# A change to a kernel

A Trainium2 kernel in raw Bass. Each change is traced through the code before it is run; then its result is given, and at the end why.

## The inputs

From the reference program:

~~~python
D_MODEL = 1024
BATCH = 1
SEQ = 512
DEPTH = 2
DEC_BATCH = 8
DEC_SEQ = 1
PAST_LEN = 4096
PAGE_SIZE = 128
N_MIXERS = 2
N_A_LAYERS = (DEPTH + 1) // 2
N_B_LAYERS = DEPTH // 2
D_CONV = D_MODEL
CONV_A_W = 3
D_RNN = D_MODEL
N_RG_BLOCKS = 8
RG_BLOCK = D_RNN // N_RG_BLOCKS
CONV_B_W = 4
RG_C = 8.0
N_GROUPS = 4
EXP_PER_GROUP = 8
N_EXPERTS = N_GROUPS * EXP_PER_GROUP
TOP_K = 2
D_EXPERT = 512
MOE_BLOCK = 128
ALPHA = (2.0 * DEPTH) ** 0.25
BETA = (8.0 * DEPTH) ** -0.25
LN_EPS = 1e-5
kernel_name = "hybrid_shortconv_rglru_hmoe_step"
~~~

The reference program's inputs, by name, type and shape:

~~~text
x_prompt: float32 [1, 512, 1024]
x_sample: float32 [8, 1, 1024]
state_conv_a: float32 [1, 8, 2, 1024]
state_conv_b: float32 [1, 8, 3, 1024]
state_h: float32 [1, 8, 1024]
a_w_in: float32 [1, 1024, 3072]
a_conv_w: float32 [1, 3, 1024]
a_w_out: float32 [1, 1024, 1024]
b_w_in: float32 [1, 1024, 2048]
b_conv_w: float32 [1, 4, 1024]
b_conv_b: float32 [1, 1024]
b_gate_a_w: float32 [1, 8, 128, 128]
b_gate_a_b: float32 [1, 1024]
b_gate_x_w: float32 [1, 8, 128, 128]
b_gate_x_b: float32 [1, 1024]
b_lambda: float32 [1, 1024]
b_w_out: float32 [1, 1024, 1024]
ln1_g: float32 [2, 1024]
ln1_b: float32 [2, 1024]
ln2_g: float32 [2, 1024]
ln2_b: float32 [2, 1024]
moe_w_group: float32 [2, 1024, 4]
moe_w_expert: float32 [2, 1024, 32]
moe_w_gate: float32 [2, 32, 1024, 512]
moe_w_up: float32 [2, 32, 1024, 512]
moe_w_down: float32 [2, 32, 512, 1024]
~~~

## The kernel

This version passes the check below. Parts that the changes do not touch are left out, as marked.

~~~python
from contextlib import ExitStack
import concourse.bass as bass
from concourse import mybir
F32 = mybir.dt.float32
BF16 = mybir.dt.bfloat16
I32 = mybir.dt.int32
ALU = mybir.AluOpType
ACT = mybir.ActivationFunctionType
AX = mybir.AxisListType.X
P = 128
D = 1024
KT = D // P
SEQ = 512
DEC = 8
T = SEQ + DEC
TT = 104
NT = T // TT
LAST = SEQ - (NT - 1) * TT
HALF = T // 2
DEPTH = 2
# ... lines 21 to 25 left out
GROUPS = 4
EPG = 8
NE = GROUPS * EPG
TOPK = 2
FE = 512
FT = FE // P
FH = FE // 2
ROWS = 64
CAP = 48
OVER = T * TOPK // CAP
NBLK = NE + OVER
MAXQ = -(-T // CAP) - 1
RING = 9
# ... lines 39 to 44 stand in the diff
R_SB = R_WA + WA
R_H = R_SB + DEC * (WB - 1)
R_WB = R_H + DEC
R_BB = R_WB + WB
# ... lines 49 to 55 stand in the diff
POS_OUT = (POS_IN[0] + U_IN[0], POS_IN[1] + U_IN[1])
POS_EXP = (POS_OUT[0] + U_OUT, POS_OUT[1] + U_OUT)
UNROLL = 3
# ... lines 59 to 62 left out
PAIR = (0, 1, 2, 3, 0, 1, 2, 0)
NC = GROUPS + NE
TRIPS = (NE - HEAD - 1) // UNROLL
TAIL = range(HEAD + TRIPS * UNROLL, NE)
def ring_slot(pos):
    return pos % RING
# ... lines 69 to 78 left out
def build(nc, a, outs):
    y_prompt, y_sample, na_p, na_s, nb_p, nb_s, nh_p, nh_s = outs
    with ExitStack() as ctx:
        def sb(name, shape, dt=F32):
            return ctx.enter_context(nc.sbuf_tensor(name, shape, dt))
        def sem(name):
            return ctx.enter_context(nc.semaphore(name))
# ... lines 86 to 99 stand in the diff
        new_cols = sb("new_cols", [P, KT, 20])
        before = sb("before", [TT, TT], BF16)
        ones = sb("ones", [TT, TT], BF16)
# ... lines 103 to 116 stand in the diff
        xT = A[:, :].rearrange("p (k t) -> p k t", k=KT)
        hT = Bt[:, :].rearrange("p (k t) -> p k t", k=KT)
        xtok = C[:TT, 0:NT * D].rearrange("p (i d) -> p i d", i=NT)
# ... lines 120 to 133 stand in the diff
            for s in shape[1:]:
# ... lines 135 to 142 left out
        lg = route([TT, NT, NC])
        gl, el = lg[:, :, :GROUPS], lg[:, :, GROUPS:]
# ... lines 145 to 150 stand in the diff
        s5 = route([TT, 16, NT])
        ohtok = route([TT, TOPK, NT, NE])
# ... lines 153 to 158 left out
        rowhot = route([TT, TOPK * NT, CAP])
        rowover = route([TT, TOPK * NT, CAP])
# ... lines 161 to 170 stand in the diff
        hidT = C[:, 5 * D + FH:5 * D + FH + FT * ROWS]
        yo = [A[:, 3 * D + KT * ROWS:4 * D], Bt[:, 7 * 512:8 * 512], C[:, 5 * D + 512:6 * D]]
# ... lines 173 to 180 stand in the diff
        act_c = sem("act_c")
# ... lines 182 to 184 left out
        loaded = sems("loaded", RING)
        first_in = sems("first_in", 2)
        freed = sem("freed")
        L = range(DEPTH)
# ... lines 189 to 206 left out
        gb_in = sem("gb_in")
# ... lines 208 to 212 left out
        xn_done = sem("xn_done")
        x1_out = sem("x1_out")
        mean_ok = sem("mean_ok")
        sq2_ok = sem("sq2_ok")
# ... lines 217 to 220 left out
        final_out = sem("final_out")
        g_mul = [sem(f"g_mul{l}") for l in L]
        v_mul = [sem(f"v_mul{l}") for l in L]
# ... lines 224 to 229 stand in the diff
        gex_ok = sem("gex_ok")
# ... lines 231 to 234 left out
        hot_ok = sem("hot_ok")
        idx_mm = sem("idx_mm")
        idx_ok = [sem(f"idx_ok{l}") for l in L]
# ... lines 238 to 245 left out
        y_act = [sem(f"y_act{l}") for l in L]
        h_mm = [sem(f"h_mm{l}") for l in L]
        h_sb = [sem(f"h_sb{l}") for l in L]
        y_out = sems("y_out", UNROLL)
        v_cur = [sem(f"v_cur{l}") for l in L]
# ... lines 251 to 257 left out
        v_y = [sem(f"v_y{l}") for l in L]
        v_ya = [sem(f"v_ya{l}") for l in L]
# ... lines 260 to 269 stand in the diff
        gates = [a["moe_w_gate"][l].rearrange("e (p k) f -> e p (k f)", k=KT) for l in L]
        ups = [a["moe_w_up"][l].rearrange("e (p k) f -> e p (k f)", k=KT) for l in L]
# ... lines 272 to 277 stand in the diff
        block = ctx.enter_context(nc.Block())
        @block.sync
        def _(sp):
            def room(pos, off=0):
                if pos >= RING:
                    sp.wait_ge(freed, pos - RING + 1 + off)
            def expert(l, pos, e, off=0):
                for u, w in enumerate((gates, ups, downs)):
# ... lines 286 to 288 left out
                    sp.dma_start(out, w[l][e]).then_inc(loaded[s], 16)
            def input_unit0(c):
# ... lines 291 to 296 stand in the diff
            def input_unit1(m):
                pos = POS_IN[1] + m
                room(pos)
                for j in range(2):
                    out = ring[:, ring_slot(pos), :].rearrange("p (k j q) -> p k j q", k=KT, j=2)
                    sp.dma_start(out[:, :, j, :], w_in1[:, :, j, m, :]).then_inc(loaded[ring_slot(pos)], 16)
# ... lines 303 to 306 left out
            sp.dma_start(xtok[:LAST, NT - 1, :], a["x_prompt"][0, SEQ - LAST:, :]).then_inc(x_in[NT - 1], 16)
# ... lines 308 to 310 left out
            for l in L:
                if l == 0:
                    for c in range(1, KT):
# ... lines 314 to 325 stand in the diff
                    out = ring[:, ring_slot(pos), :].rearrange("p (k n) -> p k n", k=KT // 2)
                    sp.dma_start(out, w_out[l][:, u * KT // 2:(u + 1) * KT // 2, :]).then_inc(loaded[ring_slot(pos)], 16)
# ... lines 328 to 333 stand in the diff
                    for j in range(UNROLL):
                        expert(l, POS_EXP[l] + 3 * (HEAD + j), i * UNROLL + (HEAD + j), i * (3 * UNROLL))
                for e in TAIL:
                    expert(l, POS_EXP[l] + 3 * e, e)
                sp.wait_ge(idx_ok[l], 2)
                n_over = sp.value_load(over_i[0:1, OVER:OVER + 1], min_val=0, max_val=OVER)
                with sp.If(n_over > 0):
                    sp.wait_ge(y_mm[l], NE)
                    with sp.Fori(0, n_over) as o:
                        sp.wait_ge(v_y[l], o + 1)
                        e = sp.value_load(over_i[0:1, bass.ds(o, 1)], min_val=0, max_val=NE - 1)
                        for u, w in enumerate((gates, ups, downs)):
                            out = ring[:, u, :] if u < 2 else ring[:, u, :].rearrange("p (m n) -> p m n", m=FT)
# ... lines 347 to 352 stand in the diff
            def step(ins):
                n[0] += 1
# ... lines 355 to 361 stand in the diff
            pool.affine_select(out=before[:, :], in_=before[:, :], compare_op=ALU.is_gt, fill=0.0,
                               base=0, pattern=[[1, TT]], channel_multiplier=-1).then_inc(consts, 1)
            pool.memset(ones[:, :], 1.0).then_inc(consts, 1)
            pool.memset(half_neg[:, :], -0.5).then_inc(consts, 1)
            pool.memset(ones_f[:, :], 1.0).then_inc(consts, 1)
            pool.memset(wr[:, :, NC:], 1.0).then_inc(consts, 1)
            pool.iota(iota[:, :], pattern=[[1, max(CAP, NBLK)]], base=0, channel_multiplier=0,
                      allow_small_or_imprecise_dtypes=True).then_inc(consts, 1)
            pool.iota(thr[:, :], pattern=[[CAP, MAXQ]], base=CAP, channel_multiplier=0,
# ... lines 371 to 386 stand in the diff
                        out=xg[e % UNROLL][:CAP], out_offset=None, in_=x1_dram[l],
# ... lines 388 to 426 stand in the diff
                for k in range(KT):
                    mm = pe.matmul(bank, lhs(k), rhs(k), start=(k == 0), stop=(k == KT - 1))
# ... lines 429 to 431 left out
            def first_turn(i):
                pe.wait_ge(x_in[i], 16 if i < NT - 1 else 32)
                if i == NT - 1:
                    pe.wait_ge(setup_dve, 1)
# ... lines 436 to 442 stand in the diff
                return mm
# ... lines 444 to 446 left out
            def conv_product(c, j, n, hf, first=False):
                s = ring_slot(c)
# ... lines 449 to 455 stand in the diff
            pe.wait_ge(setup_dve, NT)
# ... lines 457 to 459 left out
            conv_product(0, 1, 0, 1).then_inc(mm_in[0], 1)
# ... lines 461 to 469 stand in the diff
            conv_product(0, 0, 2, 0)
# ... lines 471 to 481 left out
            def input_product(c, jj, hf):
# ... lines 483 to 485 left out
                col = (1 - jj) * 2 * P + (c % 2) * P
# ... lines 487 to 491 left out
            def out_part(l, m, lo, hi, free=False):
# ... lines 493 to 500 stand in the diff
                return mm
            for l in L:
# ... lines 503 to 592 left out
                for j in range(NT):
# ... lines 594 to 611 stand in the diff
                        mm = pe.transpose(ps[:, 0, k * ROWS:(k + 1) * ROWS], xv[:, k, :], ident[:ROWS, :ROWS])
                        if free and k == 0:
                            mm.then_inc(freed, 1)
                    mm.then_inc(done, 1)
                def project(u, slot, free, prior=True):
                    for k in range(KT):
                        for hf in range(2):
                            col = k * FE + hf * FH
# ... lines 620 to 703 left out
        def _(act):
            n = [0]
            def step(ins):
                n[0] += 1
                ins.then_inc(act_c, 1)
                act.wait_ge(act_c, n[0])
            def rows_in(r, k, src):
                act.dma_start(rowt[r:r + k, :], src).then_inc(row_in, 16)
# ... lines 712 to 716 left out
            rows_in(R_SB, DEC * 3, a["state_conv_b"][0].rearrange("b w d -> (b w) d"))
            rows_in(R_H, DEC, a["state_h"][0])
# ... lines 719 to 736 stand in the diff
                return v.rearrange("p (a b) -> p a b", a=2)
            def banks(pair):
                return ps[:, 2 * pair:2 * pair + 2, :HALF]
            for c in range(KT):
                act.wait_ge(mm_in[0], 3 * c + 1)
# ... lines 742 to 752 stand in the diff
# ... lines 753 to 755 left out
                        act.activation(halves(tmp[2]), banks(2), ACT.Sigmoid,
                                       bias=feat[:, c, R_GA:R_GA + 1]).then_inc(sig_ok, 1)
                        act.wait_ge(mm_gate, 2 * c + 2)
                        act.activation(halves(tmp[3]), banks(3), ACT.Sigmoid,
                                       bias=feat[:, c, R_GX:R_GX + 1]).then_inc(sig_ok, 1)
# ... lines 761 to 807 left out
# ... lines 808 to 815 stand in the diff
                act.wait_ge(gsh_ok, l + 1)
                act.activation(gex, gsh, ACT.Exp).then_inc(gex_ok, 1)
# ... lines 818 to 827 stand in the diff
                    act.activation(gated, ps[:, 1, :FH], ACT.Silu).then_inc(silu_ok[l], 1)
                    act.wait_ge(y_mm[l], e + 1)
                    j = e0 % UNROLL
# ... lines 831 to 845 stand in the diff
# ... lines 846 to 850 left out
                act.wait_ge(idx_ok[l], 2)
                n_over = act.value_load(over_i[0:1, OVER:OVER + 1], min_val=0, max_val=OVER)
                with act.If(n_over > 0):
                    all_rows_out(act, l)
                    with act.Fori(0, n_over) as o:
                        act.wait_ge(v_gu[l], o + 1)
# ... lines 857 to 869 stand in the diff
                    act.activation(xk[i], xk[i], ACT.Identity, bias=stat[:, 4, i:i + 1],
                                   scale=stat[:, 3, i:i + 1]).then_inc(xn_done, 1)
                def into_xT(i):
                    act.wait_ge(turned2, i + 1)
# ... lines 874 to 897 stand in the diff
        def _(dve):
            n = [0]
            def step(ins):
                n[0] += 1
                ins.then_inc(dve_c, 1)
                dve.wait_ge(dve_c, n[0])
            def tsc(out, x, s1, op, s2=None, op1=None):
                return dve.tensor_scalar(out, x, s1, s2, op, op1) if op1 else dve.tensor_scalar(out, x, s1, None, op)
            tt, stt = dve.tensor_tensor, dve.scalar_tensor_tensor
            for n_, i in enumerate(FIRST_ORDER):
                dve.wait_ge(setup_mm, n_ + 1)
# ... lines 909 to 915 stand in the diff
            step(tsc(spx[:, 3, :], lam, -1.0, ALU.mult))
# ... lines 917 to 952 left out
            for c in range(KT):
# ... lines 954 to 961 left out
# ... lines 962 to 969 stand in the diff
            for l in L:
                if l == 1:
                    R, I, DEC_A, TH, G1 = tmp[2], tmp[3], tmp[4], tmp[5], tmp[8]
                    dve.wait_ge(xn_done, 2 * NT)
# ... lines 974 to 1014 left out
                def add_square(m):
# ... lines 1016 to 1019 left out
                    else:
                        dve.memset(stat[:, 7, :], 0.0).then_inc(zsum_ok, 1)
                for m in range(KT):
                    dve.wait_ge(out_mm, KT * l + m + 1)
# ... lines 1024 to 1038 stand in the diff
                    return ps[:TT, 6, 200 + c * NC:200 + (c + 1) * NC].unsqueeze(1).broadcast_to([TT, NT, NC])
# ... lines 1040 to 1043 left out
                tsc(stat[:, 2, :], stat[:, 2, :], 0.0, ALU.max, LN_EPS, ALU.add).then_inc(var_ok, 1)
# ... lines 1045 to 1052 left out
                def v10(k):
                    return s10[:, k, :]
                def over(v, n_):
                    return v.unsqueeze(2).broadcast_to([TT, NT, n_])
# ... lines 1057 to 1088 left out
                tt(rowhot, over10(v10(1), CAP), iota[:, :CAP].unsqueeze(1).broadcast_to([TT, TOPK * NT, CAP]),
                   ALU.is_equal).then_inc(hot_ok, 1)
                step(dve.tensor_copy(cnt, ps[:TT, 7, NT * NE:(NT + 1) * NE]))
# ... lines 1092 to 1099 stand in the diff
                dve.wait_ge(e_ok, l + 1)
# ... lines 1101 to 1111 left out
                def overflow():
# ... lines 1113 to 1115 left out
                    step(stt(v10(7), v10(2), float(NE - 1), v10(3), ALU.add, ALU.add))
# ... lines 1117 to 1136 stand in the diff
                def turned_rows(done, half, ready, v):
                    dve.wait_ge(done, v)
                    tt(xgT, ps[:, 0, :KT * ROWS].rearrange("p (k t) -> p k t", k=KT),
                       gb[:, 2 * l, :].unsqueeze(2).broadcast_to([P, KT, ROWS]), ALU.mult).then_inc(half, 1)
                    dve.wait_ge(half, v)
                    tt(xgT, xgT, gb[:, 2 * l + 1, :].unsqueeze(2).broadcast_to([P, KT, ROWS]), ALU.add).then_inc(ready, 1)
# ... lines 1143 to 1177 left out
                with dve.If(n_over > 0):
                    dve.wait_ge(y_mm[l], NE)
                    with dve.Fori(0, n_over) as o:
# ... lines 1181 to 1185 left out
                        dve.wait_ge(v_out[l], o * 32 + 32)
                    dve.memset(stat[:, 7, :], 0.0).then_inc(over_done[l], 1)
# ... lines 1188 to 1198 stand in the diff
                    dve.wait_ge(sq2_ok, NT * l + i + 1)
                    tsc(st(2, i), st(6, i), LN_EPS, ALU.add).then_inc(var_ok, 1)
                def scaling(i):
                    dve.wait_ge(rstd_ok, n2 + i + 1)
                    tt(st(4, i), st(1, i), st(3, i), ALU.mult).then_inc(norm_ok, 1)
                def into_xT(i):
# ... lines 1205 to 1218 stand in the diff
                    if 1 <= i <= NT:
                        variance(i - 1)
# ... lines 1221 to 1232 stand in the diff
    import numpy as np
# ... lines 1234 to 1241 left out
    outs = [nc.dram_tensor(f"out_{i}", list(s), F32, kind="ExternalOutput").ap() for i, s in enumerate(_OUTS)]
# ... lines 1243 to 1245 left out
~~~

## The check

Each version is built for the chip and then run in the instruction-level simulator with its race detector on. The run must end, and the outputs must be finite and agree with the reference within bounds. A version can fail by a data race, a semaphore race, a deadlock, NaN or inf, wrong values, a read of memory that it has not written, or a refusal by the build. The simulator fills memory that was never written with NaN and refuses most reads of bytes that still belong to an earlier tile.

## Change 1, to the kernel above

~~~diff
--- before.py
+++ after.py
@@ -39,6 +39,7 @@
 SLOT = KT * FE
 BIG = 1.0e30
 NOROW = 4096
+NODEST = 8192
 WA, WB = 3, 4
 R_SA = 0
 R_WA = R_SA + DEC * (WA - 1)
@@ -49,7 +50,11 @@
 R_GA = R_BB + 1
 R_GX = R_GA + 1
 R_LAM = R_GX + 1
-NROW = R_LAM + 1
+R_G1 = R_LAM + 1
+R_B1 = R_G1 + DEPTH
+R_G2 = R_B1 + DEPTH
+R_B2 = R_G2 + 1
+NROW = R_B2 + 1
 U_IN = (KT, KT // 2 + 1)
 U_OUT = 2
 POS_IN = (0, U_IN[0] + U_OUT + 3 * NE)
@@ -86,14 +91,15 @@
         def sems(name, n):
             return [sem(f"{name}{i}") for i in range(n)]
         x1_dram = [nc.dram_tensor(f"x1_{l}", [T, D], F32).ap() for l in range(DEPTH)]
-        rows_dram = nc.dram_tensor("yrows", [NBLK * CAP, D], F32).ap()
+        rows_dram = nc.dram_tensor("yrows", [T, TOPK, D], F32).ap()
+        half_rows = rows_dram.rearrange("t k (h n) -> (t k h) n", h=2)
         ring = sb("ring", [P, RING, SLOT])
         A = sb("A", [P, KT * T])
         Bt = sb("Bt", [P, KT * T])
         C = sb("C", [P, 6 * D])
         feat = sb("feat", [P, KT, NROW])
         wr = sb("wr", [P, KT, NC + 1])
-        gb = sb("gb", [P, 6, KT])
+        gb = sb("gb", [P, 2 * DEPTH, KT])
         ident = sb("ident", [P, P])
         conv0 = sb("conv0", [P, DEPTH, KT, DEC])
         spx = sb("spx", [P, 6, KT])
@@ -103,14 +109,14 @@
         iota = sb("iota", [TT, max(CAP, NBLK)])
         thr = sb("thr", [TT, MAXQ])
         tokid = sb("tokid", [TT, NT])
+        destid = sb("destid", [TT, TOPK, NT])
         rev = sb("rev", [TT, NE])
         ones_f = sb("ones_f", [TT, NE])
         unused = sb("unused", [TT, DEPTH])
         half_neg = sb("half_neg", [TT, NT])
         wts = sb("wts", [TT, TOPK * NT])
-        slot_i = sb("slot_i", [TT, TOPK * NT], I32)
         idx = sb("idx", [CAP, NBLK], I32)
-        cur = sb("cur", [CAP, 1], I32)
+        cur = sb("cur", [CAP, 3], I32)
         over_i = sb("over_i", [1, OVER + 1], I32)
         stat = sb("stat", [TT, 8, NT])
         ps = ctx.enter_context(nc.psum_tensor("ps", [P, 8, 512], F32))
@@ -120,14 +126,14 @@
         rowt = Bt[:NROW, 0:D]
         tmp = [C[:, i * T:(i + 1) * T] for i in range(9)]
         pad = C[:, 9 * T:10 * T + WB - 1]
-        zero = Bt[:, 3 * D:4 * D]
         xk = [C[:TT, i * D:(i + 1) * D] for i in range(NT)]
         sq, sq_sum = C[:, T:2 * T], C[:, 0:T]
         wb = C[:, 2 * T:2 * T + KT * NC].rearrange("p (k c) -> p k c", k=KT)
         new_rows = C[:20, 5 * D:6 * D]
         gain, shift = Bt[:TT, 0:D], Bt[:TT, D:2 * D]
-        picks = [[[v[:TT, (2 * i + k) * D:(2 * i + k + 1) * D] for k in range(TOPK)] for i in range(2)]
-                 for v in (Bt, A)]
+        spare = [ring[:TT, ring_slot(POS_EXP[1] + u), v * 2 * D:(v + 1) * 2 * D] for u in range(2) for v in range(2)]
+        picks = [[v.rearrange("t (k d) -> t k d", k=TOPK) for v in (*spare, last)]
+                 for last in (Bt[:TT, 0:2 * D], A[:TT, 0:2 * D])]
         rt = [0]
         def route(shape):
             n = 1
@@ -145,6 +151,7 @@
         gsh = route([TT, NT, GROUPS])
         gex = route([TT, NT, GROUPS])
         ohg = route([TT, NT, GROUPS])
+        el_at = rt[0]
         elm = route([TT, NT, NE])
         key = route([TT, NT, NE])
         oh = route([TT, TOPK, NT, NE])
@@ -161,10 +168,13 @@
         blkhot = route([TT, TOPK * NT, OVER])
         big8 = route([TT, NE, MAXQ])
         prod = route([TT, TOPK, NT * NE])
+        ohdest = Bt[:TT, el_at:el_at + TOPK * NT * NE].rearrange("p (k i e) -> p k i e", k=TOPK, i=NT)
+        blkdest = big8.rearrange("p a b -> p (a b)")[:, :TOPK * NT * OVER].rearrange("p (c o) -> p c o", o=OVER)
         lgm = rowover.rearrange("p a b -> p (a b)")[:, :NT * NC].rearrange("p (i c) -> p i c", i=NT)
         ovcmp = Bt[0:1, 0:OVER * NE].rearrange("p (a b) -> p a b", a=OVER)
         picked = sb("picked", [TT, NT, NE], BF16)
-        assert rt[0] <= 7 * 512, rt[0]
+        dest = Bt[:CAP, rt[0]:rt[0] + 2 * NBLK].bitcast(I32).rearrange("p (h b) -> p h b", h=2)
+        assert rt[0] + 2 * NBLK <= 7 * 512, rt[0]
         xg = [A[:ROWS, i * D:(i + 1) * D] for i in range(UNROLL)]
         xgT = A[:, 3 * D:3 * D + KT * ROWS].rearrange("p (k t) -> p k t", k=KT)
         gated = C[:, 5 * D:5 * D + FH]
@@ -173,8 +183,6 @@
         x_in = sems("x_in", NT)
         row_in = sem("row_in")
         wr_in = sem("wr_in")
-        zero_ok = sem("zero_ok")
-        zero_out = sem("zero_out")
         pool_c = sem("pool_c")
         consts = sem("consts")
         dve_c = sem("dve_c")
@@ -224,6 +232,7 @@
         var_ok = sem("var_ok")
         rstd_ok = sem("rstd_ok")
         x_done = sem("x_done")
+        x_done2 = sem("x_done2")
         scaled = sem("scaled")
         logit_mm = sem("logit_mm")
         gsh_ok = sem("gsh_ok")
@@ -260,10 +269,10 @@
         v_hmm = [sem(f"v_hmm{l}") for l in L]
         v_hsb = [sem(f"v_hsb{l}") for l in L]
         v_out = [sem(f"v_out{l}") for l in L]
-        pick_in = [sem(f"pick_in{l}_{j}") for l in L for j in range(2)]
+        rows_in_sb = sems("rows_in_sb", NT)
         state_out = sem("state_out")
-        w_in0 = a["a_w_in"][0].rearrange("(p k) (j m q) -> p k j m q", k=KT, j=3, m=KT)
-        w_in1 = a["b_w_in"][0].rearrange("(p k) (j m q) -> p k j m q", k=KT, j=2, m=KT // 2)
+        w_in0 = a["a_w_in"][0].rearrange("(k p) (j m q) -> p k j m q", k=KT, j=3, m=KT)
+        w_in1 = a["b_w_in"][0].rearrange("(k p) (j m q) -> p k j m q", k=KT, j=2, m=KT // 2)
         w_out = [w[0].rearrange("(k p) n -> p k n", p=P) for w in (a["a_w_out"], a["b_w_out"])]
         w_ga = a["b_gate_a_w"][0].rearrange("n p j -> p n j")
         w_gx = a["b_gate_x_w"][0].rearrange("n p j -> p n j")
@@ -272,6 +281,9 @@
         downs = [a["moe_w_down"][l].rearrange("e (m p) n -> e p m n", p=P) for l in L]
         def prompt_rows(i):
             return TT if i < NT - 1 else LAST
+        def router_weights(engine, l):
+            for name, lo, hi in (("moe_w_group", 0, GROUPS), ("moe_w_expert", GROUPS, NC)):
+                engine.dma_start(wr[:, :, lo:hi], a[name][l].rearrange("(k p) g -> p k g", k=KT)).then_inc(wr_in, 16)
         def all_rows_out(engine, l):
             for j in range(UNROLL):
                 engine.wait_ge(y_out[j], rows_target(l + 1, j, 0))
@@ -291,6 +303,11 @@
                 for j in range(3):
                     out = ring[:, ring_slot(c), :KT * 3 * P].rearrange("p (k j q) -> p k j q", k=KT, j=3)
                     sp.dma_start(out[:, :, j, :], w_in0[:, :, j, c, :]).then_inc(loaded[ring_slot(c)], 16)
+            def rows_back(l):
+                all_rows_out(sp, l)
+                sp.wait_ge(scaled, l + 1)
+                for i in range(NT):
+                    sp.dma_start(picks[l][i], rows_dram[i * TT:(i + 1) * TT]).then_inc(rows_in_sb[i], 16)
             def first_unit(j):
                 out = ring[:, 0, :KT * 3 * P].rearrange("p (k j q) -> p k j q", k=KT, j=3)
                 sp.dma_start(out[:, :, j, :], w_in0[:, :, j, 0, :]).then_inc(first_in[2 - j] if j else loaded[0], 16)
@@ -314,12 +331,15 @@
                         input_unit0(c)
                 else:
                     for m in range(KT // 2):
+                        if m == 2:
+                            rows_back(0)
                         input_unit1(m)
                     pos = POS_IN[1] + KT // 2
                     room(pos)
                     for j, w in enumerate((w_ga, w_gx)):
                         out = ring[:, ring_slot(pos), j * D:(j + 1) * D].rearrange("p (n q) -> p n q", n=KT)
                         sp.dma_start(out, w).then_inc(loaded[ring_slot(pos)], 16)
+                    router_weights(sp, 1)
                 for u in range(U_OUT):
                     pos = POS_OUT[l] + u
                     room(pos)
@@ -328,6 +348,8 @@
                 if l == 0:
                     sp.dma_start(na_s[0, :, 0, :], a["state_conv_a"][0, :, 1, :]).then_inc(state_out, 16)
                     sp.dma_start(nb_s[0, :, 0:2, :], a["state_conv_b"][0, :, 1:3, :]).then_inc(state_out, 16)
+                if l == 1:
+                    sp.wait_ge(sq2_ok, NT)
                 for e in range(HEAD):
                     expert(l, POS_EXP[l] + 3 * e, e)
                 with sp.Fori(0, TRIPS) as i:
@@ -347,6 +369,7 @@
                             sp.dma_start(out, w[l][e]).then_inc(v_load[l], 16)
                     sp.wait_ge(over_done[l], 1)
                 sp.nop()
+            rows_back(1)
         @block.gpsimd
         def _(pool):
             n = [0]
@@ -355,7 +378,6 @@
                 ins.then_inc(pool_c, 1)
                 pool.wait_ge(pool_c, n[0])
             step(pool.memset(ident[:, :], 0.0))
-            pool.memset(zero, 0.0).then_inc(zero_ok, 1)
             step(pool.memset(before[:, :], 1.0))
             pool.affine_select(out=ident[:, :], in_=ident[:, :], compare_op=ALU.not_equal, fill=1.0,
                                base=0, pattern=[[-1, P]], channel_multiplier=1).then_inc(consts, 1)
@@ -371,16 +393,18 @@
                       allow_small_or_imprecise_dtypes=True).then_inc(consts, 1)
             pool.iota(tokid[:, :], pattern=[[TT, NT]], base=-NOROW, channel_multiplier=1,
                       allow_small_or_imprecise_dtypes=True).then_inc(consts, 1)
+            pool.iota(destid[:, :, :], pattern=[[2, TOPK], [4 * TT, NT]], base=-NODEST, channel_multiplier=4,
+                      allow_small_or_imprecise_dtypes=True).then_inc(consts, 1)
             pool.iota(rev[:, :], pattern=[[-1, NE]], base=NE, channel_multiplier=0,
                       allow_small_or_imprecise_dtypes=True).then_inc(consts, 1)
-            pool.wait_ge(consts, 10)
+            pool.wait_ge(consts, 11)
             for l in L:
                 pool.wait_ge(var_ok, l + 1 + l * NT)
                 pool.tensor_tensor(stat[:, 3, :], stat[:, 2, :], half_neg[:, :], ALU.pow).then_inc(rstd_ok, 1)
                 pool.wait_ge(x1_out, 16 * NT * (l + 1))
                 pool.wait_ge(turned1, NT * (l + 1))
                 pool.wait_ge(idx_ok[l], 1)
-                for e in range(NE):
+                def gather(e):
                     if e >= UNROLL:
                         pool.wait_ge(t_mm[l], e - UNROLL + 1)
                     pool.indirect_dma_start(
@@ -388,39 +412,52 @@
                         in_offset=bass.IndirectOffsetOnAxis(ap=idx[:, e:e + 1], axis=0),
                         bounds_check=T - 1, oob_is_err=False,
                     ).then_inc(gath[UNROLL * l + e % UNROLL], 16)
-                pool.wait_ge(idx_ok[l], 2)
+                def scatter(rows, where, done):
+                    for nh in range(2):
+                        pool.indirect_dma_start(
+                            out=half_rows, out_offset=bass.IndirectOffsetOnAxis(ap=where(nh), axis=0),
+                            in_=rows[nh * ROWS:nh * ROWS + CAP, :], in_offset=None,
+                            bounds_check=2 * TOPK * T - 1, oob_is_err=False,
+                        ).then_inc(done, 16)
+                for e in range(NE + UNROLL + 1):
+                    if e < NE:
+                        gather(e)
+                    if e == UNROLL + 1:
+                        pool.wait_ge(idx_ok[l], 2)
+                    if e > UNROLL:
+                        d = e - UNROLL - 1
+                        pool.wait_ge(y_act[l], d + 1)
+                        scatter(yo[d % UNROLL], lambda nh: dest[:, nh, d:d + 1], y_out[d % UNROLL])
                 n_over = pool.value_load(over_i[0:1, OVER:OVER + 1], min_val=0, max_val=OVER)
                 with pool.If(n_over > 0):
                     pool.wait_ge(t_mm[l], NE)
+                    def settle():
+                        pool.tensor_tensor(unused[:, l:l + 1], half_neg[:, :1], half_neg[:, :1],
+                                           ALU.mult).then_inc(v_cur[l], 1)
                     with pool.Fori(0, n_over) as o:
                         pool.tensor_copy(cur[:, 0:1], idx[:, bass.ds(o + NE, 1)]).then_inc(v_cur[l], 1)
-                        pool.wait_ge(v_cur[l], o * 2 + 1)
-                        pool.tensor_tensor(unused[:, l:l + 1], half_neg[:, :1], half_neg[:, :1],
-                                           ALU.mult).then_inc(v_cur[l], 1)
+                        pool.tensor_copy(cur[:, 1:2], dest[:, 0, bass.ds(o + NE, 1)]).then_inc(v_cur[l], 1)
+                        pool.tensor_copy(cur[:, 2:3], dest[:, 1, bass.ds(o + NE, 1)]).then_inc(v_cur[l], 1)
+                        pool.wait_ge(v_cur[l], o * 5 + 3)
+                        settle()
                         pool.indirect_dma_start(
                             out=xg[0][:CAP], out_offset=None, in_=x1_dram[l],
                             in_offset=bass.IndirectOffsetOnAxis(ap=cur[:, 0:1], axis=0),
                             bounds_check=T - 1, oob_is_err=False,
                         ).then_inc(v_gath[l], 16)
-                        pool.wait_ge(v_y[l], o + 2)
+                        pool.wait_ge(v_ya[l], o + 1)
+                        settle()
+                        scatter(yo[0], lambda nh: cur[:, 1 + nh:2 + nh], v_out[l])
+                        pool.wait_ge(v_out[l], o * 32 + 32)
                     pool.wait_ge(over_done[l], 1)
                 pool.nop()
-                all_rows_out(pool, l)
-                pool.wait_ge(scaled, l + 1)
-                for i in range(NT + 1):
-                    if i < NT:
-                        if i >= 2:
-                            pool.wait_ge(sq2_ok, NT * l + i - 1)
-                        for k in range(TOPK):
-                            c = k * NT + i
-                            pool.indirect_dma_start(
-                                out=picks[l][i % 2][k], out_offset=None, in_=rows_dram,
-                                in_offset=bass.IndirectOffsetOnAxis(ap=slot_i[:, c:c + 1], axis=0),
-                            ).then_inc(pick_in[2 * l + i % 2], 16)
-                    if i >= 1:
-                        pool.wait_ge(var_ok, (l + 1) + l * NT + i)
-                        pool.tensor_tensor(stat[:, 3, i - 1:i], stat[:, 2, i - 1:i], half_neg[:, :1],
-                                           ALU.pow).then_inc(rstd_ok, 1)
+                for i in range(NT):
+                    pool.wait_ge(var_ok, (l + 1) + l * NT + i + 1)
+                    pool.tensor_tensor(stat[:, 3, i:i + 1], stat[:, 2, i:i + 1], half_neg[:, :1],
+                                       ALU.pow).then_inc(rstd_ok, 1)
+                    if l == 1 and i < NT - 1:
+                        pool.wait_ge(x_done, i + 1)
+                        pool.tensor_tensor(xk[i], xk[i], shift, ALU.add).then_inc(x_done2, 1)
         @block.tensor
         def _(pe):
             def product(bank, lhs, rhs, first=False):
@@ -436,7 +473,7 @@
                     pe.wait_ge(setup_act, 1)
                 turn_tile(xtok[:, i, :], FIRST_BANK[i], 0, i).then_inc(setup_mm, 1)
             def turn_tile(x, bank0, q, i):
-                xv = x.rearrange("r (p k) -> r k p", k=KT)
+                xv = x.rearrange("r (k p) -> r k p", k=KT)
                 for k in range(KT):
                     mm = pe.transpose(ps[:, bank0 + k // 4, (k % 4) * TT:(k % 4 + 1) * TT], xv[:, k, :],
                                       ident[:TT, :TT])
@@ -449,7 +486,7 @@
                 return product(ps[:, 2 * (n % 4) + hf, :HALF],
                                lambda k: ring[:, s, (k * 3 + j) * P:(k * 3 + j + 1) * P],
                                lambda k: xT[:, k, hf * HALF:(hf + 1) * HALF], first=first)
-            pe.wait_ge(consts, 10)
+            pe.wait_ge(consts, 11)
             warm(WARM)
             for i in FIRST_ORDER:
                 first_turn(i)
@@ -461,9 +498,9 @@
             pe.wait_ge(first_in[0], 16)
             conv_product(0, 2, 1, 0)
             conv_product(0, 2, 1, 1).then_inc(mm_in[0], 1)
-            pe.wait_ge(row_in, 16 * 9)
+            pe.wait_ge(row_in, 16 * 13)
             for r in range(KT):
-                mm = pe.transpose(ps[:, 7, r * NROW:(r + 1) * NROW], rowt[:, r * P:(r + 1) * P],
+                mm = pe.transpose(ps[:, 6 + r // 4, (r % 4) * NROW:(r % 4 + 1) * NROW], rowt[:, r * P:(r + 1) * P],
                                   ident[:NROW, :NROW])
             mm.then_inc(setup_mm, 1)
             pe.wait_ge(loaded[0], load_target(0))
@@ -493,8 +530,8 @@
                 for hf in range(2):
                     for k in range(lo, hi):
                         s = ring_slot(POS_OUT[l] + k // (KT // 2))
-                        col = (k % (KT // 2)) * D + m
-                        mm = pe.matmul(ps[:, 2 * PAIR[m] + hf, :HALF], ring[:, s, col:col + D - KT + 1:KT],
+                        col = (k % (KT // 2)) * D + m * P
+                        mm = pe.matmul(ps[:, 2 * PAIR[m] + hf, :HALF], ring[:, s, col:col + P],
                                        hT[:, k, hf * HALF:(hf + 1) * HALF], start=(k == 0), stop=(k == KT - 1))
                         if free and hf == 0 and k == lo:
                             mm.then_inc(freed, 1)
@@ -594,18 +631,23 @@
                     mm = pe.matmul(ps[:TT, 7, NT * NE:(NT + 1) * NE], ones[:, :], picked[:, j, :],
                                    start=(j == 0), stop=(j == NT - 1))
                 mm.then_inc(rank_mm, 1)
-                pe.wait_ge(hot_ok, 2 * l + 1)
+                pe.wait_ge(hot_ok, 3 * l + 1)
                 pe.wait_ge(xn_done, 2 * NT * l + NT)
                 for c in range(TOPK * NT):
                     mm = pe.matmul(ps[:CAP, 5, :NE], rowhot[:, c, :], ohtok[:, c // NT, c % NT, :],
                                    start=(c == 0), stop=(c == TOPK * NT - 1))
                 mm.then_inc(idx_mm, 1)
                 def overflow_rows():
-                    pe.wait_ge(hot_ok, 2 * l + 2)
-                    for c in range(TOPK * NT):
-                        mm = pe.matmul(ps[:CAP, 5, :OVER], rowover[:, c, :], blkhot[:, c, :],
-                                       start=(c == 0), stop=(c == TOPK * NT - 1))
-                    mm.then_inc(idx_mm, 1)
+                    def sums(at, n_, lhs, rhs):
+                        for c in range(TOPK * NT):
+                            mm = pe.matmul(ps[:CAP, 5, at:at + n_], lhs[:, c, :], rhs(c),
+                                           start=(c == 0), stop=(c == TOPK * NT - 1))
+                        return mm
+                    pe.wait_ge(hot_ok, 3 * l + 2)
+                    sums(64, NE, rowhot, lambda c: ohdest[:, c // NT, c % NT, :]).then_inc(idx_mm, 1)
+                    pe.wait_ge(hot_ok, 3 * l + 3)
+                    sums(128, OVER, rowover, lambda c: blkhot[:, c, :])
+                    sums(192, OVER, rowover, lambda c: blkdest[:, c, :]).then_inc(idx_mm, 1)
                 def turn_rows(x, done, free=False):
                     xv = x.rearrange("r (p k) -> r k p", k=KT)
                     for k in range(KT):
@@ -719,18 +761,19 @@
             rows_in(R_WB, WB, a["b_conv_w"][0])
             for r, name in ((R_BB, "b_conv_b"), (R_GA, "b_gate_a_b"), (R_GX, "b_gate_x_b"), (R_LAM, "b_lambda")):
                 rows_in(r, 1, a[name])
-            for j, (name, l) in enumerate((("ln1_g", 0), ("ln1_b", 0), ("ln1_g", 1), ("ln1_b", 1), ("ln2_g", 0), ("ln2_b", 0))):
-                act.dma_start(gb[:, j, :], a[name][l].rearrange("(p k) -> p k", k=KT)).then_inc(gb_in, 16)
-            def router_weights(l):
-                for name, lo, hi in (("moe_w_group", 0, GROUPS), ("moe_w_expert", GROUPS, GROUPS + NE)):
-                    act.dma_start(wr[:, :, lo:hi],
-                                  a[name][l].rearrange("(p k) g -> p k g", k=KT)).then_inc(wr_in, 16)
+            rows_in(R_G1, DEPTH, a["ln1_g"])
+            rows_in(R_B1, DEPTH, a["ln1_b"])
+            rows_in(R_G2, 1, a["ln2_g"][0:1])
+            rows_in(R_B2, 1, a["ln2_b"][0:1])
+            for l in L:
+                for j, name in enumerate(("ln1_g", "ln1_b")):
+                    act.dma_start(gb[:, 2 * l + j, :], a[name][l].rearrange("(p k) -> p k", k=KT)).then_inc(gb_in, 16)
             for n_, i in enumerate(FIRST_ORDER):
                 act.wait_ge(setup_mm, n_ + 1)
                 act.activation(xT[:, 4:8, i * TT:(i + 1) * TT],
                                ps[:, FIRST_BANK[i] + 1, :4 * TT].rearrange("p (k t) -> p k t", k=4),
                                ACT.Copy).then_inc(setup_act, 1)
-            router_weights(0)
+            router_weights(act, 0)
             act.wait_ge(lam_ok, 1)
             act.activation(spx[:, 2, :], spx[:, 1, :], ACT.Exp, scale=-1.0).then_inc(lam_ok, 1)
             def halves(v):
@@ -742,11 +785,6 @@
                 if c >= 2:
                     act.wait_ge(ev_b[0], c - 1)
                 act.activation(halves(tmp[c % 2]), banks((3 * c) % 4), ACT.Copy).then_inc(ev_a[0], 1)
-                if c == 1:
-                    act.wait_ge(zero_ok, 1)
-                    for i in range(NE * CAP, NBLK * CAP, P):
-                        n = min(P, NBLK * CAP - i)
-                        act.dma_start(rows_dram[i:i + n, :], zero[:n]).then_inc(zero_out, 16)
             for l in L:
                 if l == 1:
                     def recurrence_gates(c):
@@ -808,8 +846,7 @@
                 act.wait_ge(norm_ok, l + 1 + l * NT)
                 for i in range(NT):
                     act.wait_ge(turned1, NT * l + i + 1)
-                    act.activation(xk[i].rearrange("r (p k) -> r k p", k=KT),
-                                   ps[:TT, 2 * (i % 3):2 * (i % 3) + 2, :].rearrange("r a (k p) -> r (a k) p", k=4),
+                    act.activation(xk[i].rearrange("r (a b) -> r a b", a=2), ps[:TT, 2 * (i % 3):2 * (i % 3) + 2, :],
                                    ACT.Identity, bias=stat[:, 4, i:i + 1], scale=stat[:, 3, i:i + 1]).then_inc(xn_done, 1)
                     act.wait_ge(xn_done, 2 * NT * l + i + 1)
                     act.dma_start(x1_dram[l][i * TT:(i + 1) * TT, :], xk[i]).then_inc(x1_out, 16)
@@ -818,10 +855,6 @@
                 act.wait_ge(d_ok, l + 1)
                 act.activation(s5[:, 8, :], s5[:, 7, :], ACT.Exp).then_inc(e_ok, 1)
                 act.wait_ge(state_out, 16 * (4, 8)[l])
-                def rows_to_dram(row, rows, done):
-                    for nh in range(2):
-                        act.dma_start(rows_dram[bass.ds(row, CAP), nh * 512:(nh + 1) * 512],
-                                      rows[nh * ROWS:nh * ROWS + CAP, :]).then_inc(done, 16)
                 def expert(e, e0, trip=0):
                     act.wait_ge(gu_mm[l], e + 1)
                     act.wait_ge(hid_ok[l], e)
@@ -831,15 +864,11 @@
                     if e0 >= UNROLL:
                         act.wait_ge(y_out[j], rows_target(l, j, e0 // UNROLL) + trip * 32)
                     act.activation(yo[j], ps[:, 2, :], ACT.Copy).then_inc(y_act[l], 1)
-                    act.wait_ge(y_act[l], e + 1)
-                    rows_to_dram(e * CAP, yo[j], y_out[j])
                 for e in range(HEAD):
                     expert(e, e)
                     if e == 0:
                         act.wait_ge(idx_ok[l], 2)
                         norm_loads(2 * l)
-                        if l == 0:
-                            router_weights(1)
                     if e == 2 and l == 1:
                         act.wait_ge(scaled, l + 1)
                         norm_loads(2 * l + 1)
@@ -857,13 +886,11 @@
                         act.activation(gated, ps[:, 1, :FH], ACT.Silu).then_inc(v_silu[l], 1)
                         act.wait_ge(v_y[l], o + 2)
                         act.activation(yo[0], ps[:, 2, :], ACT.Copy).then_inc(v_ya[l], 1)
-                        act.wait_ge(v_ya[l], o + 1)
-                        rows_to_dram(o * CAP + NE * CAP, yo[0], v_out[l])
                         act.wait_ge(v_out[l], o * 32 + 32)
                 act.nop()
                 def spread(i):
                     act.wait_ge(mean_ok, NT * l + i + 1)
-                    act.activation(picks[l][i % 2][0], xk[i], ACT.Square, bias=stat[:, 5, i:i + 1], scale=1.0 / 32,
+                    act.activation(picks[l][i][:, 0, :], xk[i], ACT.Square, bias=stat[:, 5, i:i + 1], scale=1.0 / 32,
                                    accum_out=stat[:, 6, i:i + 1]).then_inc(sq2_ok, 1)
                 def normal(i):
                     act.wait_ge(norm_ok, l + 1 + l * NT + i + 1)
@@ -874,24 +901,24 @@
                     for k in range(4, KT):
                         mm = act.activation(xT[:, k, i * TT:(i + 1) * TT],
                                             ps[:, 5 + 2 * (i % 2), (k - 4) * TT:(k - 3) * TT], ACT.Identity,
-                                            bias=gb[:, 5, k:k + 1], scale=gb[:, 4, k:k + 1])
+                                            bias=feat[:, k, R_B2:R_B2 + 1], scale=feat[:, k, R_G2:R_G2 + 1])
                     mm.then_inc(xT_act, 1)
+                def result(i):
+                    rows = prompt_rows(i)
+                    act.wait_ge(x_done2, i + 1)
+                    act.dma_start(y_prompt[0, i * TT:i * TT + rows, :], xk[i][:rows]).then_inc(final_out, 16)
+                    if rows < TT:
+                        act.dma_start(y_sample[:, 0, :], xk[i][rows:]).then_inc(final_out, 16)
                 spread(0)
                 for i in range(NT):
                     if i + 1 < NT:
                         spread(i + 1)
-                    if l == 0:
-                        normal(i)
-                        if i >= 1:
-                            into_xT(i - 1)
-                    else:
-                        rows = prompt_rows(i)
-                        act.wait_ge(x_done, i + 1)
-                        act.dma_start(y_prompt[0, i * TT:i * TT + rows, :], xk[i][:rows]).then_inc(final_out, 16)
-                        if rows < TT:
-                            act.dma_start(y_sample[:, 0, :], xk[i][rows:]).then_inc(final_out, 16)
-                if l == 0:
-                    into_xT(NT - 1)
+                    normal(i)
+                    if l == 0 and i >= 1:
+                        into_xT(i - 1)
+                    if l == 1 and i >= 1:
+                        result(i - 1)
+                into_xT(NT - 1) if l == 0 else result(NT - 1)
             act.wait_ge(final_out, 16 * (NT + 1))
             act.wait_ge(state_out, 16 * 8)
         @block.vector
@@ -909,7 +936,7 @@
                 dve.tensor_copy(xT[:, 0:4, i * TT:(i + 1) * TT],
                                 ps[:, FIRST_BANK[i], :4 * TT].rearrange("p (k t) -> p k t", k=4)).then_inc(setup_dve, 1)
             dve.wait_ge(setup_mm, NT + 1)
-            dve.tensor_copy(feat[:, :, :], ps[:, 7, :KT * NROW].rearrange("p (c r) -> p c r", c=KT)
+            dve.tensor_copy(feat[:, :, :].rearrange("p (a c) r -> p a (c r)", a=2), ps[:, 6:8, :4 * NROW]
                             ).then_inc(setup_dve, 1)
             dve.wait_ge(setup_dve, NT + 1)
             lam = feat[:, :, R_LAM]
@@ -962,8 +989,6 @@
                 step(stt(tmp[2][:, :SEQ], pad[:, 1:SEQ + 1], tap(R_WA + 1, c), tmp[2][:, :SEQ], ALU.mult, ALU.add))
                 step(stt(tmp[3], u, tap(R_WA + 2, c), tmp[2], ALU.mult, ALU.add))
                 dve.wait_ge(mm_in[0], 3 * c + 3)
-                if c * T + T > 3 * D:
-                    dve.wait_ge(zero_out, 16 * -(-OVER * CAP // P))
                 tt(halves(hT[:, c, :]), banks((3 * c + 2) % 4), halves(tmp[3]), ALU.mult).then_inc(h_done[0], 1)
             def st(r, i):
                 return stat[:, r, i:i + 1]
@@ -1024,15 +1049,15 @@
                     stt(halves(xT[:, m, :]), halves(xT[:, m, :]), ALPHA, banks(PAIR[m]), ALU.mult, ALU.add).then_inc(zT_done, 1)
                     if m == 0:
                         dve.wait_ge(wr_in, 32 * (l + 1))
-                        dve.wait_ge(gb_in, 16 * 6)
-                        tt(wb, wr[:, :, :NC], gb[:, 2 * l + 1, :].unsqueeze(2).broadcast_to([P, KT, NC]), ALU.mult)
-                        tt(wr[:, :, :NC], wr[:, :, :NC], gb[:, 2 * l, :].unsqueeze(2).broadcast_to([P, KT, NC]),
+                        dve.wait_ge(gb_in, 16 * 2 * DEPTH)
+                        tt(wb, wr[:, :, :NC], feat[:, :, R_B1 + l].unsqueeze(2).broadcast_to([P, KT, NC]), ALU.mult)
+                        tt(wr[:, :, :NC], wr[:, :, :NC], feat[:, :, R_G1 + l].unsqueeze(2).broadcast_to([P, KT, NC]),
                            ALU.mult).then_inc(wg_ok, 1)
                     else:
                         add_square(m - 1)
                 add_square(KT - 1)
                 dve.wait_ge(logit_mm, l + 1)
-                dve.wait_ge(consts, 10)
+                dve.wait_ge(consts, 11)
                 def by_token(v):
                     return v.unsqueeze(2).broadcast_to([TT, NT, NC])
                 def by_logit(c):
@@ -1092,8 +1117,11 @@
                 step(tt(big8, cnt.unsqueeze(2).broadcast_to([TT, NE, MAXQ]),
                         thr[:, :].unsqueeze(1).broadcast_to([TT, NE, MAXQ]), ALU.is_gt))
                 step(dve.tensor_reduce(nbl, big8, AX, ALU.add))
-                dve.wait_ge(idx_mm, 2 * l + 1)
+                dve.wait_ge(idx_mm, 3 * l + 1)
                 tsc(idx[:, :NE], ps[:CAP, 5, :NE], float(NOROW), ALU.add).then_inc(idx_ok[l], 1)
+                for k in range(TOPK):
+                    ins = tt(ohdest[:, k], oh[:, k], over(destid[:, k, :], NE), ALU.mult)
+                ins.then_inc(hot_ok, 1)
                 dve.wait_ge(gex_ok, l + 1)
                 step(dve.tensor_reduce(v5(2), gex, AX, ALU.add))
                 step(dve.reciprocal(v5(3), v5(2)))
@@ -1117,20 +1145,23 @@
                     step(tt(v10(7), v10(7), v10(5), ALU.subtract))
                     step(tt(v10(7), v10(7), v10(6), ALU.mult))
                     step(tt(v10(7), v10(7), v10(5), ALU.add))
-                    step(stt(slot_i[:, :], v10(7), float(CAP), v10(4), ALU.mult, ALU.add))
                     step(tt(rowover, over10(v10(4), CAP), iota[:, :CAP].unsqueeze(1).broadcast_to([TT, TOPK * NT, CAP]),
                             ALU.is_equal))
                     step(tt(blkhot, over10(v10(7), OVER),
                             iota[:, NE:NBLK].unsqueeze(1).broadcast_to([TT, TOPK * NT, OVER]), ALU.is_equal))
                     for k in range(TOPK):
-                        b = blkhot[:, k * NT:(k + 1) * NT, :]
-                        ins = tt(b, b, over(tokid[:, :], OVER), ALU.mult)
+                        b = slice(k * NT, (k + 1) * NT)
+                        tt(blkdest[:, b, :], blkhot[:, b, :], over(destid[:, k, :], OVER), ALU.mult)
+                        ins = tt(blkhot[:, b, :], blkhot[:, b, :], over(tokid[:, :], OVER), ALU.mult)
                     ins.then_inc(hot_ok, 1)
                     step(tt(ovcmp, cum[0:1, :].unsqueeze(1).broadcast_to([1, OVER, NE]),
                             iota[0:1, :OVER].unsqueeze(2).broadcast_to([1, OVER, NE]), ALU.is_le))
                     step(dve.tensor_reduce(s10[0:1, 8:12, :].rearrange("p a b -> p (a b)")[:, :OVER], ovcmp, AX, ALU.add))
-                    dve.wait_ge(idx_mm, 2 * l + 2)
-                    tsc(idx[:, NE:], ps[:CAP, 5, :OVER], float(NOROW), ALU.add)
+                    dve.wait_ge(idx_mm, 3 * l + 3)
+                    tsc(idx[:, NE:], ps[:CAP, 5, 128:128 + OVER], float(NOROW), ALU.add)
+                    for nh in range(2):
+                        tsc(dest[:, nh, :NE], ps[:CAP, 5, 64:64 + NE], float(NODEST + nh), ALU.add)
+                        tsc(dest[:, nh, NE:], ps[:CAP, 5, 192:192 + OVER], float(NODEST + nh), ALU.add)
                     dve.tensor_copy(over_i[:, OVER:], cum[0:1, NE - 1:])
                     tsc(over_i[:, :OVER], s10[0:1, 8:12, :].rearrange("p a b -> p (a b)")[:, :OVER], float(NE - 1),
                         ALU.min).then_inc(idx_ok[l], 1)
@@ -1188,11 +1219,11 @@
                 dve.nop()
                 n2 = l + 1 + l * NT
                 def first_choice(i):
-                    dve.wait_ge(pick_in[2 * l + i % 2], 32 * (i // 2 + 1))
-                    step(stt(xk[i], picks[l][i % 2][0], wts[:, i:i + 1], xk[i], ALU.mult, ALU.add))
+                    dve.wait_ge(rows_in_sb[i], 16 * (l + 1))
+                    step(stt(xk[i], picks[l][i][:, 0, :], wts[:, i:i + 1], xk[i], ALU.mult, ALU.add))
                 def second_choice(i):
                     z = xk[i]
-                    step(stt(z, picks[l][i % 2][1], wts[:, NT + i:NT + i + 1], z, ALU.mult, ALU.add, accum_out=st(0, i)))
+                    step(stt(z, picks[l][i][:, 1, :], wts[:, NT + i:NT + i + 1], z, ALU.mult, ALU.add, accum_out=st(0, i)))
                     tsc(st(1, i), st(0, i), -1.0 / D, ALU.mult)
                     tsc(st(5, i), st(0, i), -1.0 / (32 * D), ALU.mult).then_inc(mean_ok, 1)
                 def variance(i):
@@ -1205,14 +1236,17 @@
                     dve.wait_ge(turned2, i + 1)
                     for k in range(4):
                         mm = tsc(xT[:, k, i * TT:(i + 1) * TT], ps[:, 4 + 2 * (i % 2), k * TT:(k + 1) * TT],
-                                 gb[:, 4, k:k + 1], ALU.mult, gb[:, 5, k:k + 1], ALU.add)
+                                 feat[:, k, R_G2:R_G2 + 1], ALU.mult, feat[:, k, R_B2:R_B2 + 1], ALU.add)
                     mm.then_inc(xT_dve, 1)
                 def affine(i):
                     if i == 0:
                         dve.wait_ge(par_in, 32 * 3)
-                    step(stt(xk[i], xk[i], st(1, i), gain, ALU.add, ALU.mult))
-                    dve.wait_ge(rstd_ok, n2 + i + 1)
-                    stt(xk[i], xk[i], st(3, i), shift, ALU.mult, ALU.add).then_inc(x_done, 1)
+                    dve.wait_ge(xn_done, 3 * NT + i + 1)
+                    tt(xk[i], xk[i], gain, ALU.mult).then_inc(x_done, 1)
+                    if i == NT - 1:
+                        dve.wait_ge(x_done, NT)
+                        dve.wait_ge(x_done2, NT - 1)
+                        tt(xk[i], xk[i], shift, ALU.add).then_inc(x_done2, 1)
                 for i in range(NT + 2):
                     if i < NT:
                         first_choice(i)
@@ -1221,12 +1255,9 @@
                     if i < NT:
                         second_choice(i)
                     if 1 <= i <= NT:
-                        if l == 0:
-                            scaling(i - 1)
-                        else:
-                            affine(i - 1)
-                    if l == 0 and i >= 2:
-                        into_xT(i - 2)
+                        scaling(i - 1)
+                    if i >= 2:
+                        into_xT(i - 2) if l == 0 else affine(i - 2)
 _OUTS = [(1, SEQ, D), (DEC, 1, D), (1, 1, WA - 1, D), (1, DEC, WA - 1, D), (1, 1, WB - 1, D),
          (1, DEC, WB - 1, D), (1, 1, D), (1, DEC, D)]
 def kernel(**inputs):
~~~

### Trace

1. Hunks in order.
- NODEST, seven new feature rows up to NROW, and a smaller `gb`.
- `rows_dram` becomes [T,2,D] with view `half_rows`. `zero`, `slot_i` and `pick_in` go. `picks` moves to ring slots plus Bt/A.
- `destid`, `ohdest`, `blkdest`, `dest` and a wider `cur` appear. New semaphores are `x_done2` and `rows_in_sb`.
- Input weights, `turn_tile` and `wr` turn to "(k p)" order, and output columns are now `m * P`.
- SP gains `rows_back`, `router_weights(sp, 1)` and a wait on `sq2_ok`.
- Pool gains scatters and, in layer 1, additions to `xk`.
- PE: rows to banks 6 and 7, three sums in bank 5, new `hot_ok` counts.
- ACT drops row stores and gains `result`.
- DVE changes counts and `affine`, and calls `scaling` in both layers.

2. Feature rows. R_SA=0, R_WA=16, R_SB=19, R_H=43, R_WB=51, R_BB=55, GA 56, GX 57, LAM 58, G1 59, B1 61, G2 63, B2 64, NROW 65. Four blocks take 260 fp32, inside a 512-column bank. Nine row loads plus four give 13, matching `row_in` at 16*13. The copy reads `ps[:, 6:8, :260]` as [P,2,260], the shape of its output. Is bank 6 reused before that copy ends? The printed products before it are n=0, 1 and 2, in banks 0 to 5; n=3 lies in left-out lines, so that one stays open.

3. Feature order. `xT[:, k]` now holds features k*128+p. `w_in0`, `w_in1`, `wr` and the transposed rows all follow this, and output block m uses columns m*128 on. Expert rows keep "(p k)" in `turn_rows`, `gates`, `ups` and `gb`. The two orders meet only through `xk`, stored in natural order by "r (a b)". `gb_in` receives four loads and is awaited at 16*2*2=64. Consistent.

4. Index sums. `destid` is 4t+2k-8192; adding 8192+nh gives row 4t+2k+nh of `half_rows`. An empty row gives at least 8192, above the bound 2079, and is skipped. OVER is 21, so `blkdest` needs 210 of `big8`'s 320 columns, after the `nbl` reduction has read it. `ohdest` covers `elm` and `key`, 320 columns; no printed line reads them afterwards, though some nearby lines are left out. `hot_ok` and `idx_mm` each rise by three per layer, as the waits ask.

5. Could three groups in bank 5 spoil one another? They run one after another at columns 64, 128 and 192. The Trainium skill's PSUM page says `first_mm` clears written bits and leaves data, and each group is complete before the next starts. No partial sum is lost. The first DVE read of the bank precedes `hot_ok` 3l+2, which PE awaits before column 64.

6. Scatter pacing. At e=4 Pool issues `gather(4)` (needs `t_mm` 2), waits for `idx_ok` 2, then `y_act` 1, then scatters expert 0. At e=20 it scatters 16; at e=35 it scatters 31. Each scatter adds 32 to its `y_out`, as the ACT stores did. ACT waits for the scatter three experts back, while Pool's gathers run four ahead of its scatters, so the printed waits show no cycle. Destination rows are distinct because each (token, choice) has one place. In the overflow path `v_cur` rises by 3+1+1=5 per trip, agreeing with `o * 5 + 3`, and `cur` is rewritten only after `v_out` reaches 32(o+1).

7. Ring space for `picks`. POS_IN[1]=106, POS_OUT[1]=111 and POS_EXP[1]=113, so the spare slots are 5 and 6. Their last users are positions 104 and 105, expert 31 of layer 0, finished when its `y_out` is full. Positions 106 to 112 take slots 7, 8, 0, 1, 2, 3 and 4. Could position 113 overwrite a pick still in use? `sp.wait_ge(sq2_ok, NT)` requires all five spreads of layer 0, and each follows both choices. That closes it. `router_weights(sp, 1)` follows `rows_back(0)`, hence follows the layer 0 logits.

8. End of layer 1, Pool. The loop is: wait `var_ok` for i, `pow` with `rstd_ok` plus one, then for i<4 `pool.wait_ge(x_done, i + 1)` and the addition of `shift`. Can the `pow` for tile 1 be reached? Pool must first see `x_done` at 1. The only printed increments of `x_done` are in DVE's `affine`; `affine(0)` gives the first.

9. DVE for l=1, n2 = 1+1+5 = 7. `rstd_ok` has counted 1+5 in layer 0 and one more in layer 1, so it enters at 7.
- i=0: `first_choice(0)`, `second_choice(0)`.
- i=1: `variance(0)` raises `var_ok`; Pool's `pow` for tile 0 brings `rstd_ok` to 8. `scaling(0)` waits for 7+0+1=8 and passes. `affine` is not called, since `i >= 2` is false.
- i=2: `variance(1)`, `second_choice(2)`, then `scaling(1)`, which waits for `rstd_ok` at 9. Only afterwards does `affine(i - 2)` = `affine(0)` stand.

10. Pool after tile 0's `pow` sits at `x_done` ≥ 1. The 9th `rstd_ok` is the `pow` of tile 1, behind that wait in Pool's stream. DVE needs 9 before it issues `affine(0)`. Could ACT break the ring? ACT runs `spread` and `normal(0)`, which raise `sq2_ok` and `xn_done`, neither of which is what the two engines await. `x_done2` comes from Pool or from `affine(4)`. The ring is closed, with no data dependence.

11. Layer 0 check: the inner wait is guarded by `l == 1`, so Pool runs all five `pow` operations freely. The stall belongs to layer 1 alone.

12. Remaining. Without the stall, `xn_done` at 3*5+i+1 would match 10 from layer 0, 5 from the first pass of layer 1, then `normal(i)`. `affine(4)` waits `x_done2` at 4 before its own addition, which makes the fifth. Final output counts are unchanged.

13. Weighing: the left-out n=3 product and the reuse of `elm` are only possible concerns. The cycle between `scaling(1)` and Pool's wait on `x_done` is certain on every schedule. The forecast is that the run stops in the last normalisation of layer 1, DVE waiting for `rstd_ok` 9 and Pool for `x_done` 1.

Verdict before the run: it deadlocks (chance of passing: 3 in 100).

### Result

The version failed with a data race.

~~~text
RaceCondition: Single-core race (core 0)
READ(Bt) without proper synchronization with prior op WRITE(Bt) which is DVE instruction #177, but this READ is only synchronized with DVE instructions through #163.
Prior Instruction I-5012 : DVE TensorTensor out=[dt.float32@Bt_set:[[4160, 1], [1, 672]]] in=[dt.float32@Bt_set+1344:[[4160, 1], [0, 21], [1, 32]], dt.float32@iota_set:[[53, 1], [1, 21], [0, 32]]] op=AluOpType.is_le  update:S[dve_c]++1
Current Instruction I-2156 :  PE Matmult wait:S[hot_ok]>=2 out=[dt.float32@ps_set+2624:[[4096, 48], [1, 32]]] in=[dt.float32@Bt_set+240:[[4160, 104], [1, 32]], dt.float32@Bt_set+1628:[[4160, 104], [1, 48]]] start_tensor_calc=True stop_tensor_calc=False tile_size=(128, 64) tile_position=(0, 0) 
~~~

## Trying a fix

The message's prior op writes `ovcmp`, 21*32=672 columns from 0. Its current op, PE in layer 0 (`hot_ok` 2), reads `ohdest` at 240 (`el_at` = 180+3*20) and `rowhot` at 1628, writing bank 5 from column 64 (2624 = 5*512+64). So `ohdest`, columns 240 to 559, lies under `ovcmp`; step 4 looked only for later reads. PE is synchronized with DVE only through #163, while #177 may overwrite partition 0 first. The change set this off by placing `ohdest` there. DVE must see `idx_mm` 3l+2, the end of those sums, before `ovcmp`; a wait needs no new space. Behind it, steps 8 to 10 hold: `scaling(1)` needs Pool's second `pow`, which waits for `affine(0)`. Pool's additions must lag one tile.

~~~diff
--- before.py
+++ after.py
@@ -456,7 +456,7 @@
                     pool.tensor_tensor(stat[:, 3, i:i + 1], stat[:, 2, i:i + 1], half_neg[:, :1],
                                        ALU.pow).then_inc(rstd_ok, 1)
-                    if l == 1 and i < NT - 1:
-                        pool.wait_ge(x_done, i + 1)
-                        pool.tensor_tensor(xk[i], xk[i], shift, ALU.add).then_inc(x_done2, 1)
+                    if l == 1 and i >= 1:
+                        pool.wait_ge(x_done, i)
+                        pool.tensor_tensor(xk[i - 1], xk[i - 1], shift, ALU.add).then_inc(x_done2, 1)
         @block.tensor
         def _(pe):
@@ -1155,4 +1155,5 @@
                         ins = tt(blkhot[:, b, :], blkhot[:, b, :], over(tokid[:, :], OVER), ALU.mult)
                     ins.then_inc(hot_ok, 1)
+                    dve.wait_ge(idx_mm, 3 * l + 2)
                     step(tt(ovcmp, cum[0:1, :].unsqueeze(1).broadcast_to([1, OVER, NE]),
                             iota[0:1, :OVER].unsqueeze(2).broadcast_to([1, OVER, NE]), ALU.is_le))
~~~

PE raises `idx_mm` 3l+2 without needing `ovcmp`, and DVE waited for 3l+3 shortly afterwards anyway, so no new cycle appears. In layer 1, `affine(j)` needs only `pow` through tile j+1, and Pool adds tile j after that `pow`; four additions still precede DVE's fifth. The remaining risk is a further fault after routing, since the run stopped in layer 0: the overflow loop's two `settle` writes and reuse of `elm` near left-out lines. Passing is somewhat more likely than not. Chance of passing: 66 in 100.

The patched version passed the check.

The run confirms both mended places together: the check ends with no race and no stall; a chip was not tried. Neither hunk ran alone, so the `x_done` hunk is not proven separately. The patch cures the overlap and gives up running `ovcmp` and its reduction beside PE's column-64 sums. Moving the existing wait for `idx_mm` 3l+3 above `ovcmp` would also serve. The try's "must lag one tile" is too strict: by the printed waits, calling `affine(i - 2)` before `scaling(i - 1)` on DVE would break the circle too (not run). No part of the change is undone.

## Why change 1 failed

A write over columns that another engine still has to read needs a wait that is met only once that read is done; program order on DVE does not supply it. The rule comes from the message and the code. The `ovcmp` lines also stand in the kernel before the change, where `ohdest` did not exist and none of the printed routing operands that PE reads from `Bt` (`rowhot`, `ohtok`, `rowover`, `blkhot`) lies below column 672.

For the stall: two in-order engines deadlock when each waits for an increment that stands behind the other's wait, even where the data dependences alone form no circle.

The Trainium skill's overview adds that engines run independently and that unsynchronised access to the same memory is a real hazard, so a chip run can scatter rows wrongly (not run).

The trace in hindsight. Step 4 stopped short: "`ohdest` covers `elm` and `key`, 320 columns; no printed line reads them afterwards". It looked for late readers of the old contents and not for later writers over the new ones. The printed `ovcmp` definition, OVER = 21 from that same step, and the `route` shapes were enough to find the overlap, and the printed DVE order puts the `ovcmp` write before the `idx_mm` wait.

Steps 8 to 10 stand on recount, though no run reached that cycle. Only the words "with no data dependence" in step 10 are too wide: `scaling(1)` reads the `st(3, 1)` that Pool's `pow` writes, and Pool's addition reads the `xk[0]` that `affine(0)` writes. What closes the ring is program order, which puts that `pow` behind Pool's wait and `affine(0)` behind `scaling(1)`.

Step 13 erred in ranking: the stall lies at the end of layer 1, whereas the race is reported in layer 0's routing. Its listed further concerns omitted `ovcmp`. Step 1 also miscounts: `NROW` goes from 59 to 65, which is six new feature rows, not seven; the slip has no bearing on the fault.

To carry over. When a change makes a scratch range carry new data to another engine, list every later write over those columns, hard-coded aliases such as `Bt[0:1, 0:OVER * NE]` included, and find the wait that holds each back until the other engine has read.
